# A change to a kernel

A Trainium2 kernel in raw Bass for eight cores. Each change is traced through the code before it is run; then its result is given, and at the end why.

## The inputs

From the reference program:

~~~python
D_MODEL = 1024
BATCH = 8
SEQ = 2048
DEPTH = 1
DEC_BATCH = 128
DEC_SEQ = 8
MIX_WIDTH = D_MODEL
GLA_WIDTH = MIX_WIDTH // 2
CONV_CH = MIX_WIDTH - GLA_WIDTH
GLA_HEADS = 4
GLA_DV = GLA_WIDTH // GLA_HEADS
GLA_DK = GLA_DV // 2
GLA_KW = GLA_HEADS * GLA_DK
GATE_RANK = 16
GATE_NORM = 16.0
GLA_CHUNK = 16
CONV_K = 3
D_FF = 4 * D_MODEL
N_MOD = 6
EPS = 1e-6
IN_SIZES = (GLA_KW, GLA_KW, GLA_WIDTH, GATE_RANK, GLA_WIDTH, CONV_CH, CONV_CH, CONV_CH)
D_IN_PROJ = 2 * GLA_KW + 2 * GLA_WIDTH + GATE_RANK + 3 * CONV_CH
def setup_inputs(seed: int = 0) -> dict:
    key = jax.random.key(seed)
    ks = jax.random.split(key, 24)
    nrm = lambda k, s, sc: jax.random.normal(k, s, jnp.float32) * sc
    return {
        "x_prompt": nrm(ks[0], (BATCH, SEQ, D_MODEL), 1.0),
        "x_sample": nrm(ks[1], (DEC_BATCH, DEC_SEQ, D_MODEL), 1.0),
        "state_gla": nrm(ks[2], (DEPTH, DEC_BATCH, GLA_HEADS, GLA_DK, GLA_DV), 0.3),
        "state_conv": nrm(ks[3], (DEPTH, DEC_BATCH, CONV_K - 1, CONV_CH), 1.0),
        "c_prompt": nrm(ks[4], (BATCH, D_MODEL), 1.0),
        "c_sample": nrm(ks[5], (DEC_BATCH, D_MODEL), 1.0),
        "w_ada": nrm(ks[6], (DEPTH, D_MODEL, N_MOD * D_MODEL), 0.5 * D_MODEL ** -0.5),
        "b_ada": nrm(ks[7], (DEPTH, N_MOD * D_MODEL), 0.02),
        "norm1_g": 1.0 + nrm(ks[8], (DEPTH, D_MODEL), 0.02),
        "w_in": nrm(ks[9], (DEPTH, D_MODEL, D_IN_PROJ), D_MODEL ** -0.5),
        "w_gate_up": nrm(ks[10], (DEPTH, GATE_RANK, GLA_KW), GATE_RANK ** -0.5),
        "b_gate": nrm(ks[11], (DEPTH, GLA_KW), 0.02),
        "gla_norm_g": 1.0 + nrm(ks[12], (DEPTH, GLA_WIDTH), 0.02),
        "w_conv": nrm(ks[13], (DEPTH, CONV_K, CONV_CH), CONV_K ** -0.5),
        "w_out": nrm(ks[14], (DEPTH, MIX_WIDTH, D_MODEL), MIX_WIDTH ** -0.5),
        "norm2_g": 1.0 + nrm(ks[15], (DEPTH, D_MODEL), 0.02),
        "w_up": nrm(ks[16], (DEPTH, D_MODEL, D_FF), D_MODEL ** -0.5),
        "w_down": nrm(ks[17], (DEPTH, D_FF, D_MODEL), D_FF ** -0.5),
        "final_g": 1.0 + nrm(ks[18], (D_MODEL,), 0.02),
    }
~~~

## The kernel

This version passes the check below. Parts that the changes do not touch are left out, as marked.

~~~python
from contextlib import ExitStack
import numpy as np
import ml_dtypes
import concourse.bass as bass
import concourse.mybir as mybir
from concourse.bass_utils import run_bass_kernel_spmd
F32 = mybir.dt.float32
BF16 = mybir.dt.bfloat16
AF = mybir.ActivationFunctionType
ALU = mybir.AluOpType
EPS = 1e-6
NCORES = 8
D = 1024
DIN = 3088
DFF = 4096
NE = 8
ESZ = DFF // NE
NT = 17
LAST = NT - 1
NX = 5
NB = 4
SPOS = 9
LAG = 3
NBLK = 9
NU = NBLK * NE
DT = NT + 4
VECS = (1, 0, 2, 4, 3, 5)
VEC_SLOT = {0: 0, 1: 1, 3: 2, 4: 3}
ADA_SLOT = (0, 1, 2, 0, 1, 2, 1, 2, 0, 1, 2, 0)
ADA_USE = [ADA_SLOT[:j + 1].count(ADA_SLOT[j]) for j in range(12)]
MOD_AT = {6: 6, 7: 7, 8: 9, 9: 8, 10: 10, 12: 11}
def V(apobj, dims):
    return bass.AP(apobj.tensor, apobj.offset, [list(apobj.ap[0])] + [list(d) for d in dims])
C_BG, C_WC, C_NG, C_GG, C_BA, C_EP, C_ES, C_SMT = 0, 2, 14, 30, 34, 82, 210, 338
NCF = 354
CB_ID, CB_MP, CB_MS, CB_SP, CB_SS = 0, 128, 256, 384, 640
NCB = 896
# ... lines 38 to 50 left out
    cb[:, CB_MS:CB_MS + 128] = (s <= t) & (s // 8 == t // 8)
    cb[:, CB_SP:CB_SP + 256] = (np.arange(256)[None, :] % 128 != 0)
    cb[:, CB_SS:CB_SS + 256] = (np.arange(256)[None, :] % 8 != 0)
    return cf, cb.astype(ml_dtypes.bfloat16)
def row_of(i):
    return i if i < SPOS else i - 1
def block_tiles(b):
    return [j for j in (2 * b, 2 * b + 1) if j < NT]
SEL_IN = {5: (10, 0), 6: (10, 1), 7: (11, 0), 8: (11, 1)}
def evac_after(u):
    d = u - LAG
    return d // NE if d >= 0 and d % NE == NE - 1 else None
def norms_in(u):
    b, e = u // NE, u % NE
    first, second = (2, 6) if b else (6, 7)
    if e in (first, second) and b + 1 < NBLK:
        j = 2 * (b + 1) + (e == second)
        if j < NT:
            return [NT + j]
    return []
def x_slot(n):
    return n if n < 7 else (n - 7) % NX
def x_use(n):
    return len([m for m in range(n + 1) if x_slot(m) == x_slot(n)])
def late_outs(k):
    return {5: (0, 1, None), 6: (2, 3, 4)}.get(k, (k - 2 if k > 6 else None, None, None))
def pe_order():
    yield "bT", 0
    yield "bT", 1
    yield "mod", 0
    yield "bT", 2
    yield "bT", 3
    yield "mod", 1
    yield "vpart", 0
    yield "mod", 2
    yield "vpart", 1
    yield "mod", 3
    yield "vpart", 2
    yield "vpart", 3
    yield "bgu", 0
    yield "bgu", 1
    for m in range(4):
        yield "bqk", m
    yield "r", 0
    yield "r", 1
    yield "att", 0
    yield "r", 2
    yield "r", 3
    yield "bH", 0
    yield "o", 0
    yield "kv", 0
    for c in (1, 2, 3):
        yield "bH", c
    yield "att", 1
    yield "oT", 0
    yield "T", 4
    yield "bC", 0
    yield "o", 1
    yield "kv", 1
    for c in (1, 2, 3):
        yield "bC", c
    yield "att", 2
    yield "oT", 1
    for k in range(NB, NT):
        head, mid, end = late_outs(k)
        yield "gz", k
        yield "H", k
        if head is not None:
            yield "out", head
        if k > NB:
            yield "att", k - 1
            yield "C", k
        yield "gu", k
        yield "v", k
        if k == NB:
            yield "o", 2
            yield "kv", 2
            yield "mod", 4
            yield "bB", 0
            yield "bB", 1
            yield "mod", 5
            yield "bB", 2
            yield "att", 3
# ... lines 134 to 155 left out
        if k in MOD_AT:
            yield "mod", MOD_AT[k]
        if k == NB:
            yield "B", k
# ... lines 160 to 180 left out
    yield "oT", LAST
    yield "up", 4
    yield "out", LAST
    yield "down", 0
    yield "down", 1
    for u in range(5, NU + LAG):
        if u < NU:
            yield "up", u
            for n in norms_in(u):
                if n < DT:
                    yield "T", n
        if u in SEL_IN:
            yield "sel", SEL_IN[u]
        yield "down", u - LAG
def vparts(q):
    return {0: [(-1, (0,)), (0, (0,)), (1, (0,)), (2, (0,))],
            1: [(-1, (1,)), (0, (1,)), (1, (1,)), (2, (1,)), (3, (0, 1))]}.get(q, [(j, (q,)) for j in range(-1, NB)])
def block_size(u):
    return 128 * len(block_tiles(u // NE))
def fills_of(u):
    return 4 * block_size(u) // 512
BANK = {"gz": 0, "gu": 0, "mod": 0, "v": 1, "oT": 1, "C": 2, "r": 3,
        "att": 4, "o": 4, "qk": 5, "kT": 5, "kv": 5, "B": 6, "T": 7, "H": 7}
UPS = (0, 1, 6, 7)
FIRST = (2, 3, 6, 7, 0)
def bank_uses():
    used, fills = {}, [0] * 8
    ring = [0]
    ring_first = [0]
    def use(key, bank):
        fills[bank] += 1
        used[key] = (bank, fills[bank])
    def next_up():
        ring[0] += 1
        return UPS[(ring[0] - 1) % 4]
    for what, i in pe_order():
        if what == "vpart":
            for j, quarters in vparts(i):
                if 0 in quarters:
                    use(("bgz", 0) if j < 0 else ("v", j), (2, 3, 1, 4, 5)[j + 1])
        elif what == "bgu":
            use((what, i), 6 + i)
        elif what in ("bqk", "bH", "bC", "bB") or (what == "r" and i < NB) or (what == "mod" and i in (4, 5)):
            use((what, i), FIRST[ring_first[0] % 5])
            ring_first[0] += 1
        elif what == "mod" and i < 4:
            use(("mod", i), 0)
        elif what == "bT":
            if i == NB - 1:
                for q in range(4):
                    use(("bT", q), 4 + q)
        elif what == "T":
            bank = 7 if i != NT else 2
            if i > NT + 1:
                bank = next_up()
            use(("T", i), bank)
        elif what == "sel":
            use(("sel", i), next_up() if i[0] >= 10 else {(4, 1): 3, (5, 1): 6}.get(i, 0))
        elif what == "out":
            use(("out", i, 0), 3 if i in (1, 3) else 2)
            use(("out", i, 1), 2 if i in (1, 3) else 3)
        elif what == "att":
            use(("kT", i), 5)
            use(("att", i), 4)
        elif what == "kvs":
            use((what, i), 0 if i == 6 else (5, 1)[i % 2])
        elif what == "up":
            for f in range(fills_of(i)):
                use(("up", i, f), next_up())
        elif what == "down":
            if i % NE == 0:
                for t in range(len(block_tiles(i // NE))):
                    for half in range(2):
# ... lines 254 to 257 left out
def build_program():
    nc = bass.Bass("TRN2", target_bir_lowering=False)
    def din(name, shape, dt=F32):
        return nc.dram_tensor(name, list(shape), dt, kind="ExternalInput").ap()
    def dout(name, shape):
        return nc.dram_tensor(name, list(shape), F32, kind="ExternalOutput").ap()
# ... lines 264 to 285 left out
    x1d = nc.dram_tensor("x1_spill", [NT * 128, D], F32, kind="Internal").ap()
    U = bank_uses()
    with ExitStack() as es:
        E = es.enter_context
        def sb(name, shape, dt=F32):
            return E(nc.sbuf_tensor(name, list(shape), dt))
        def sem(name):
            return E(nc.semaphore(name))
        wmix = sb("wmix", [128, 4224 + 5 * 4096 + 8192], BF16)
        wpre = sb("wpre", [128, 6 * 4096], BF16)
        late = sb("late", [128, 4096])
        w_vg = wmix[:, 0:4224].rearrange("p (k n) -> p k n", k=8)
        mix_chunk = [wmix[:, 4224 + 4096 * i:4224 + 4096 * (i + 1)] for i in range(7)]
        w_H, w_C, w_r, w_B, w_qk = [mix_chunk[i].rearrange("p (k n) -> p k n", k=8) for i in range(5)]
# ... lines 300 to 318 left out
        G = [sb("G_p", [128, D]), sb("G_s", [128, D])]
# ... lines 320 to 367 left out
        ss4 = sb("ss4", [128, 12])
        epsb = sb("epsb", [128, 1])
        eps_ap = epsb[:, 0:1]
        def flat(t):
            return t[:, :, :].rearrange("p a b -> p (a b)")
        aT = [flat(hT[0]), flat(hT[1]), flat(za).bitcast(BF16), flat(zb).bitcast(BF16), flat(hin).bitcast(BF16)]
        pb = [E(nc.psum_tensor(f"pb{i}", [128, 512], F32)) for i in range(8)]
        pbb = [p[:, :].bitcast(BF16) for p in pb]
        ident_b = cst_b[:, CB_ID:CB_ID + 128]
        in_cst, in_cst2, in_cT, in_brow, in_us = sem("in_cst"), sem("in_cst2"), sem("in_cT"), sem("in_b_row"), sem("in_u_s")
        in_ada = [sem(f"in_ada{i}") for i in range(3)]
        in_vg = [sem(f"in_w_vg{i}") for i in range(2)]
        in_H, in_C, in_r, in_B, in_qk = [sem(f"in_w_{n}") for n in ("H", "C", "r", "B", "qk")]
        in_wo = sem("in_w_out")
        in_up = [sem(f"in_up{e}") for e in range(NE)]
        in_dn = [sem(f"in_dn{e}") for e in range(NE)]
        in_x = [sem(f"in_x{i}") for i in range(NX + 2)]
        in_xfirst = [sem(f"in_xfirst{i}") for i in range(NB + 1)]
        out_x = [sem(f"out_x{i}") for i in range(NX + 2)]
        in_sg, in_fg = sem("in_sg"), sem("in_fg")
        out_gs, out_cs, out_cp, out_gp = sem("out_glas"), sem("out_convs"), sem("out_convp"), sem("out_glap")
        full = [sem(f"bank_full{i}") for i in range(8)]
        free = [sem(f"bank_free{i}") for i in range(8)]
        cleared, nbg_neg, c_exp, c_sig, c_silu = [sem(n) for n in ("cleared", "nbg_neg", "c_exp", "c_sig", "c_silu")]
        modpost, qm_clear = sem("modpost"), sem("qm_clear")
        tap_c, tap_b, z_first = sem("tap_c"), sem("tap_b"), sem("z_first")
        sq_done, ln_done, rstd_ready, mod_s = sem("sq_done"), sem("ln_done"), sem("rstd_ready"), sem("mod_s")
        xn_ready, xn_read = sem("xn_ready"), sem("xn_read")
        er_exp, er_ln, er_sig, srr_ready = sem("er_exp"), sem("er_ln"), sem("er_sig"), sem("srr_ready")
        z_a, z_b, z_ab, z_c, z_ready, u_shift, u_state = [sem(n) for n in ("z_a", "z_b", "z_ab", "z_c", "z_ready", "u_shift", "u_state")]
        el_ready, cum_ready, eq_ready, ek_ready = sem("el_ready"), sem("cum_ready"), sem("eq_ready"), sem("ek_ready")
        qin_ready = sem("qin_ready")
        qm_ready, qm_read, km_ready, sg_cast, sg_ready = [sem(n) for n in ("qm_ready", "qm_read", "km_ready", "sg_cast", "sg_ready")]
        o_sq, o_ln, o_rstd = sem("o_sq"), sem("o_ln"), sem("o_rstd")
        S_cast, T_ready = sem("S_cast"), sem("T_ready")
        x1_added, y_added, f_sq, f_ln, f_rstd, fin_done = [sem(n) for n in ("x1_added", "y_added", "f_sq", "f_ln", "f_rstd", "fin_done")]
        relu_done = sem("relu_done")
        y_last, f_half = sem("y_last"), sem("f_half")
        in_T, h2_ready, h2_scaled = [sem(f"in_T{i}") for i in range(2)], sem("h2_ready"), sem("h2_scaled")
        block = E(nc.Block())
        CONSTS_IN = 16 * 3
        def mod_bc(slot):
            return V(modT[:, slot, 0, 1:2], [[17, 8], [1, 16], [0, 8]])
        def by_seq(v):
            return v.rearrange("p (k s t) -> p k s t", k=8, s=16)
        def part(i):
            return slice(128 * i, 128 * (i + 1))
        def h_dst(n, kc):
            if n < NB:
                return hTb[:, kc, part(n)]
            if n < NT:
                return hT[n % 2][:, kc, :]
            j = n - NT
            return h2T[(j // 2) % 2][:, kc, (j % 2) * 128:(j % 2 + 1) * 128]
        def v_of(i):
            return v_b4[:, 512 * i:512 * (i + 1)] if i < NB else v_bf[i % 2]
        def sr_of(i):
            return f5[:, 512 * i:512 * (i + 1)] if i < NB else sr[i % 2]
        def er_of(i):
            return flat(hin) if i < NB and i % 2 else er[:, :]
        def mix_of(i, kc):
            return mixTb[:, kc, part(i)] if i < NB else mixT[i % 2][:, kc, :]
        def qin_of(i, hh):
            return qinb[hh][:, :, part(i)] if i < NB else qinz[hh]
        def kin_of(i):
            return kinb[:, :, part(i)] if i < NB else kin
        def eq_last(i, c):
            t = 512 * c + 128 * i + 127
            return eqb[:, t:t + 1] if i < NB else eq[i % 2][:, c, 127:128]
        def gates(i):
            return 1 if i < NB else i - NB + 2
        def qins(i):
            return 2 * (i - NB + 1)
        def conv_no(i):
            return i - NB + 1
        U_SHIFTS = LAST - NB + 1
        def h2_tile(j):
            return h2T[(j // 2) % 2][:, :, (j % 2) * 128:(j % 2 + 1) * 128]
        def transposed(n):
            return in_T[n % 2], 16 * len([m for m in range(DT, n + 1) if m % 2 == n % 2])
        def h2_count(j):
            return len([m for m in range(DT - NT, j + 1) if m != SPOS])
        RELU = {}
        FILLS = [(u, f) for u in range(NU) for f in range(fills_of(u))]
        for u, f in FILLS:
            RELU[u, f] = len(RELU) + 1
        def tensor_program(pe):
            def filled(key):
                pe.wait_ge(full[U[key][0]], U[key][1])
            def emptied(key):
                pe.wait_ge(free[U[key][0]], U[key][1])
            def take(key):
                b, n = U[key]
                if n > 1:
                    pe.wait_ge(free[b], n - 1)
                return b
            def group(b, out, lhsT, rhs, nk, signal=True):
                for kc in range(nk):
                    m = pe.matmul(out, lhsT=lhsT(kc), rhs=rhs(kc), start=(kc == 0), stop=(kc == nk - 1))
                if signal:
                    m.then_inc(full[b], 1)
            def by_feature(key, w, h):
                b = take(key)
                for j in range(4):
                    group(b, pb[b][:, j * 128:(j + 1) * 128], lambda kc: w[:, kc, j * 128:(j + 1) * 128],
                          lambda kc: h[:, kc, :], 8, j == 3)
            for what, i in pe_order():
                if what == "mod":
                    b = take(("mod", i))
                    pe.wait_ge(c_silu, 1)
                    a = ada[ADA_SLOT[i]]
# ... lines 479 to 482 left out
                                  lambda kc: scT[:, kc, :], 8, h == 3)
                    else:
                        group(b, pb[b][0:17, 0:512], lambda kc: scT[:, kc, :], lambda kc: a[:, kc, :], 8)
                elif what == "sel":
                    j, g = i
                    b = take(("sel", i))
                    emptied(("mod", j))
                    pe.wait_ge(in_brow, 64 if j >= 10 else 32)
                    esel = cst_f[0:18, C_EP:C_EP + 128] if g == 0 else cst_f[0:18, C_ES:C_ES + 128]
                    pe.matmul(pb[b][:, :], lhsT=esel, rhs=modc[j % 2][:, :], start=True, stop=True).then_inc(full[b], 1)
                elif what == "bT":
                    pe.wait_ge(in_cst, CONSTS_IN)
                    pe.wait_ge(xn_ready, i + 1)
                    for kc in range(8):
                        c0 = (kc % 2) * 512 + i * 128
                        t = pe.transpose(out=pbb[4 + kc // 2][:, c0:c0 + 128], in_=xn[i % 2][:, kc * 128:(kc + 1) * 128], identity=ident_b)
                        if i == NB - 1 and kc % 2:
                            t.then_inc(full[4 + kc // 2], 1)
                    if i < NB - 1:
                        t.then_inc(xn_read, 1)
                elif what == "T":
                    b = take(("T", i))
                    pe.wait_ge(in_cst, CONSTS_IN)
                    pe.wait_ge(xn_ready, i + 1)
                    for kc in range(8):
                        t = pe.transpose(out=pbb[b][:, kc * 128:(kc + 1) * 128], in_=xn[i % 2][:, kc * 128:(kc + 1) * 128],
                                         identity=ident_b)
                    t.then_inc(full[b], 1)
                elif what == "gz":
                    b = take(("gz", i))
                    pe.wait_ge(in_vg[1], 16)
                    if i == SPOS:
                        pe.wait_ge(mod_s, 1)
                    else:
                        emptied(("T", i))
                    group(b, pb[b][0:16, 0:128], lambda kc: w_vg[:, kc, 512:528], lambda kc: hT[i % 2][:, kc, :], 8)
                elif what == "vpart":
                    pe.wait_ge(in_vg[i // 2], 16)
                    emptied(("bT", i))
                    for j, quarters in vparts(i):
                        key = ("bgz", 0) if j < 0 else ("v", j)
                        b = take(key) if 0 in quarters else U[key][0]
                        for q in quarters:
                            for kc in (2 * q, 2 * q + 1):
                                if j < 0:
                                    m = pe.matmul(pb[b][0:16, :], lhsT=w_vg[:, kc, 512:528], rhs=hTb[:, kc, :], start=(kc == 0), stop=(kc == 7))
                                else:
                                    m = pe.matmul(pb[b][:, :], lhsT=h_dst(j, kc), rhs=w_vg[:, kc, 0:512], start=(kc == 0), stop=(kc == 7))
                        if i == 3:
                            m.then_inc(full[b], 1)
                elif what == "bgu":
                    b = take((what, i))
                    emptied(("bgz", 0))
                    pe.wait_ge(in_cst, CONSTS_IN)
                    pe.matmul(pb[b][:, :], lhsT=wg_sb[0:16, i * 128:(i + 1) * 128], rhs=gzb, start=True, stop=True).then_inc(full[b], 1)
                elif what in ("bqk", "bH", "bC", "bB"):
                    w, arrived = {"bqk": (w_qk, in_qk), "bH": (w_H, in_H), "bC": (w_C, in_C), "bB": (w_B, in_B)}[what]
                    pe.wait_ge(arrived, 16)
                    b = take((what, i))
                    group(b, pb[b][:, :], lambda kc: w[:, kc, i * 128:(i + 1) * 128], lambda kc: hTb[:, kc, :], 8)
                elif what == "H":
                    pe.wait_ge(in_H, 16)
                    by_feature(("H", i), w_H, hT[i % 2])
                elif what == "C":
                    pe.wait_ge(in_C, 16)
                    by_feature(("C", i), w_C, hT[i % 2])
                elif what == "B":
                    pe.wait_ge(in_B, 16)
                    by_feature(("B", i), w_B, hT[i % 2])
                elif what == "qk":
                    pe.wait_ge(in_qk, 16)
                    by_feature(("qk", i), w_qk, hT[i % 2])
                elif what == "gu":
                    b = take(("gu", i))
                    for c in range(2):
                        m = pe.matmul(pb[b][:, 128 + c * 128:256 + c * 128], lhsT=wg_sb[0:16, c * 128:(c + 1) * 128],
                                      rhs=gz_sb, start=True, stop=True)
                    m.then_inc(full[b], 1)
                elif what == "v":
                    b = take(("v", i))
                    group(b, pb[b][:, :], lambda kc: h_dst(i, kc), lambda kc: w_vg[:, kc, 0:512], 8)
                elif what == "r":
                    b = take(("r", i))
                    pe.wait_ge(in_r, 16)
                    group(b, pb[b][:, :], lambda kc: h_dst(i, kc), lambda kc: w_r[:, kc, :], 8)
                elif what == "att":
                    b = take(("kT", i))
# ... lines 570 to 579 left out
                    for h in range(4):
                        m = pe.matmul(pb[b][:, h * 128:(h + 1) * 128], lhsT=kin_of(i)[:, h // 2, :], rhs=qin_of(i, h % 2)[:, h // 2, :],
                                      start=True, stop=True)
                    m.then_inc(full[b], 1)
                elif what == "o":
# ... lines 585 to 591 left out
                    for h in range(4):
                        ocol = pb[b][:, h * 128:(h + 1) * 128]
                        m = pe.matmul(ocol, lhsT=attm[:, h, :], rhs=v_of(i)[:, h * 128:(h + 1) * 128], start=True, stop=False)
                        if i != SPOS:
                            m = pe.matmul(ocol, lhsT=qin_of(i, h % 2)[:, h // 2, :], rhs=S_bf[:, h // 2, :], start=False, stop=True)
                        else:
                            pe.wait_ge(qm_ready, h + 1)
# ... lines 599 to 603 left out
                elif what == "kv":
                    emptied(("kT", i))
                    b = take(("kv", i))
                    for h in range(4):
                        c, hh = h // 2, h % 2
                        m = pe.matmul(pb[b][hh * 64:(hh + 1) * 64, c * 128:(c + 1) * 128], lhsT=kin_tok[:, h * 64:(h + 1) * 64],
                                      rhs=v_of(i)[:, h * 128:(h + 1) * 128], start=True, stop=True)
                    m.then_inc(full[b], 1)
                elif what == "kvs":
                    b = take((what, i))
                    for q in (2 * i, 2 * i + 1):
                        pe.wait_ge(km_ready, q + 1)
                        for h in range(4):
                            c, hh = h // 2, h % 2
                            c0 = (q % 2) * 256 + c * 128
                            m = pe.matmul(pb[b][hh * 64:(hh + 1) * 64, c0:c0 + 128], lhsT=km[:, q % 8, h * 64:(h + 1) * 64],
                                          rhs=v_of(SPOS)[:, h * 128:(h + 1) * 128], start=True, stop=True)
                    m.then_inc(full[b], 1)
                elif what == "oT":
# ... lines 623 to 634 left out
                elif what == "up":
                    b8, e = i // NE, i % NE
                    T = block_size(i)
# ... lines 638 to 645 left out
                        if b8 == SPOS // 2:
                            pe.wait_ge(mod_s, 2)
                    per = 512 // T
                    for f in range(fills_of(i)):
                        b = take(("up", i, f))
                        for q in range(per):
                            fc = f * per + q
                            group(b, pb[b][:, q * T:(q + 1) * T], lambda kc: wup_sb[e][:, kc, fc * 128:(fc + 1) * 128],
                                  lambda kc: h2T[b8 % 2][:, kc, 0:T], 8, q == per - 1)
                elif what == "down":
                    b8, e = i // NE, i % NE
                    T = block_size(i)
                    if b8 == 0:
                        pe.wait_ge(in_dn[e], 16)
                    for f in range(fills_of(i)):
                        emptied(("up", i, f))
                    parts = [(i, t, half) for t in range(len(block_tiles(b8))) for half in range(2)]
                    if i == NU - 2:
                        parts = [(i, 0, 0)]
                    elif i == NU - 1:
                        parts = [(i, 0, 0), (i - 1, 0, 1), (i, 0, 1)]
                    for u, t, half in parts:
                        e = u % NE
                        key = ("down", b8, t, half)
                        b = take(key) if e == 0 else U[key][0]
                        for kc in range(4):
                            m = pe.matmul(pb[b][:, :], lhsT=aT[u % 5][:, kc * T + t * 128:kc * T + t * 128 + 128],
                                          rhs=wdn_sb[e][:, kc, half * 512:(half + 1) * 512],
                                          start=(e == 0 and kc == 0), stop=(e == NE - 1 and kc == 3))
                        if e == NE - 1:
                            m.then_inc(full[b], 1)
        def act_order():
            yield "silu", 0
            for n in range(4):
                yield "sq", n
            yield "bT", 1
            yield "bT", 3
            yield "sq", 4
            yield "bgz", 0
            yield "v", 0
            yield "bgu", 0
            yield "v", 1
            yield "bln", 0
            yield "v", 2
            yield "beq", 0
            yield "v", 3
            yield "r", 0
            yield "r", 1
            yield "kT", 0
            yield "r", 2
            yield "r", 3
            yield "bH", 0
            yield "bH", 1
            yield "o", 0
            yield "bH", 2
            yield "bH", 3
            yield "kT", 1
            yield "oT", 0
            yield "o", 1
            yield "kT", 2
            yield "oT", 1
            for k in range(NB, NT):
                if k > NB:
                    yield "oT", k - 2
                yield "gz", k
                yield "H", k
                if k == SPOS:
                    yield "sg_cast", 0
                if k == LAST:
                    yield "sq", NT + 1
                if k > NB:
                    yield "kT", k - 1
                yield "gu", k
# ... lines 719 to 760 left out
        def scalar_program(act):
            def filled(key):
                act.wait_ge(full[U[key][0]], U[key][1])
            def emptied(key):
                act.wait_ge(free[U[key][0]], U[key][1])
            fins = 0
            for what, i in act_order():
# ... lines 768 to 776 left out
                    filled(("sel", i))
                    b = U["sel", i][0]
                    if j == 10 and g == 0:
                        emptied(("out", LAST, 0))
                        emptied(("out", LAST, 1))
                    act.activation(out=G[g][:, (j % 2) * 512:(j % 2 + 1) * 512], in_=pb[b][:, :], func=AF.Copy).then_inc(free[b], 1)
                elif what == "sg_cast":
                    act.wait_ge(in_sg, 16)
                    for g in range(4):
                        act.activation(out=Ssbf[:, 4 * g:4 * g + 4, :, :], in_=sg[:, 4 * g:4 * g + 4, :, :], func=AF.Copy).then_inc(sg_cast, 1)
                elif what == "sq":
                    c = 3 * (i % 2)
                    if i <= NB:
                        act.wait_ge(in_xfirst[i], 16)
                    else:
                        act.wait_ge(in_x[x_slot(i)], 16 * (x_use(i) - (x_slot(i) <= NB)))
                    if i == 0:
                        act.wait_ge(cleared, 1)
                    elif i == NB + 1:
                        filled(("bT", 3))
                    elif 1 < i < NB + 1:
                        act.wait_ge(xn_read, i - 1)
                    elif i >= DT + 2:
                        act.wait_ge(*transposed(i - 2))
                    elif i > 1:
                        filled(("T", i - 2))
                    act.activation(out=xn[i % 2][:, :], in_=xr[x_slot(i)], func=AF.Square, accum_out=ss[:, c:c + 1]).then_inc(sq_done, 1)
                    act.wait_ge(sq_done, i + 1)
                    act.activation(out=ss[:, c + 1:c + 2], in_=ss[:, c:c + 1], func=AF.Ln, scale=1.0 / D, bias=eps_ap).then_inc(ln_done, 1)
                    act.wait_ge(ln_done, i + 1)
                    act.activation(out=ss[:, c + 2:c + 3], in_=ss[:, c + 1:c + 2], func=AF.Exp, scale=-0.5).then_inc(rstd_ready, 1)
                elif what == "bT":
                    b = U["bT", i][0]
                    act.wait_ge(modpost, 2 * i + 2)
                    emptied(("mod", i))
                    filled(("bT", i))
                    for kc in (2 * i, 2 * i + 1):
                        a = act.activation(out=hTb[:, kc, :], in_=pbb[b][:, (kc % 2) * 512:(kc % 2 + 1) * 512], func=AF.Identity,
                                           scale=modT[:, 0, kc, 0:1], bias=modT[:, 1, kc, 0:1])
                    a.then_inc(free[b], 1)
                elif what == "bgz":
                    filled((what, i))
                    b = U[what, i][0]
                    act.activation(out=gzb, in_=pb[b][0:16, :], func=AF.Copy).then_inc(free[b], 1)
                elif what == "bgu":
                    act.wait_ge(nbg_neg, 1)
                    for c in range(2):
                        filled(("bgu", c))
                        b = U["bgu", c][0]
                        act.activation(out=elb[:, 512 * c:512 * (c + 1)], in_=pb[b][:, :], func=AF.Exp,
                                       scale=-1.0, bias=nbg[:, c:c + 1]).then_inc(free[b], 1)
                elif what == "bln":
                    emptied(("bgu", 0))
                    emptied(("bgu", 1))
                    act.activation(out=elb, in_=elb, func=AF.Ln, bias=1.0).then_inc(el_ready, 1)
                elif what == "beq":
                    act.wait_ge(cum_ready, 1)
                    act.activation(out=eqb, in_=cumb, func=AF.Exp, scale=-1.0 / 16).then_inc(eq_ready, 1)
                    act.activation(out=ekb, in_=cumb, func=AF.Exp, scale=1.0 / 16).then_inc(ek_ready, 1)
                elif what == "km":
                    emptied(("kT", SPOS))
                    if i == 0:
                        act.wait_ge(x1_added, 2 * SPOS)
                        act.wait_ge(in_cst2, 32)
                    if i >= 4:
                        filled(("kvs", i - 4))
                    for q in (2 * i, 2 * i + 1):
                        act.activation(out=km[:, q % 8, :], in_=kin_tok, func=AF.Copy,
                                       scale=cst_f[:, C_SMT + q:C_SMT + q + 1]).then_inc(km_ready, 1)
                elif what == "bH":
                    filled((what, i))
                    b = U[what, i][0]
                    act.activation(out=z_b4[:, i, :], in_=pb[b][:, :], func=AF.Copy).then_inc(free[b], 1)
                elif what == "gz":
                    filled(("gz", i))
                    act.activation(out=gz_sb, in_=pb[0][0:16, 0:128], func=AF.Copy).then_inc(free[0], 1)
# ... lines 853 to 926 left out
                elif what == "relu":
                    for f in range(fills_of(i)):
# ... lines 929 to 936 left out
                        else:
                            emptied(("up", *FILLS[n - 3]))
                        act.activation(out=rl[(n - 1) % 2], in_=pb[b][:, :], func=AF.Relu).then_inc(relu_done, 1)
                elif what == "fin" and i == LAST:
                    x = xr[x_slot(NT + i)]
                    act.wait_ge(fin_done, LAST - 1)
                    act.wait_ge(y_added, 2 * LAST + 1)
                    act.activation(out=xn[0][:, 0:512], in_=x[:, 0:512], func=AF.Square, scale=1.0 / 32, accum_out=ss[:, 0:1]).then_inc(f_sq, 1)
                    act.wait_ge(f_sq, LAST + 1)
                    act.activation(out=ss[:, 1:2], in_=ss[:, 0:1], func=AF.Identity, bias=eps_ap).then_inc(f_half, 1)
                    act.wait_ge(y_last, 1)
                    act.activation(out=xn[0][:, 512:1024], in_=x[:, 512:1024], func=AF.Square, scale=1.0 / 32, accum_out=ss[:, 2:3]).then_inc(f_sq, 1)
                    act.wait_ge(f_sq, LAST + 2)
                    act.wait_ge(f_half, 1)
                    act.activation(out=ssf[:, 1:2], in_=ss[:, 2:3], func=AF.Ln, bias=ss[:, 1:2]).then_inc(f_ln, 1)
                    act.wait_ge(f_ln, LAST + 1)
                    act.activation(out=ssf[:, 2:3], in_=ssf[:, 1:2], func=AF.Exp, scale=-0.5).then_inc(f_rstd, 1)
                elif what == "fin":
                    c = 3 * (i % 2)
                    x = xr[x_slot(NT + i)]
                    last = max(n for n in range(NT, min(NT + 2 * (i // 2) + 4, 2 * NT)) if n % 2 == 0)
                    if last < DT:
                        filled(("T", last))
                    else:
                        act.wait_ge(*transposed(last))
                    act.wait_ge(y_added, 2 * (i + 1))
                    if i >= 2:
                        act.wait_ge(fin_done, i - 1)
                    act.activation(out=xn[0][:, :], in_=x, func=AF.Square, accum_out=ssf[:, c:c + 1]).then_inc(f_sq, 1)
                    act.wait_ge(f_sq, i + 1)
                    act.activation(out=ssf[:, c + 1:c + 2], in_=ssf[:, c:c + 1], func=AF.Ln, scale=1.0 / D, bias=eps_ap).then_inc(f_ln, 1)
                    act.wait_ge(f_ln, i + 1)
                    act.activation(out=ssf[:, c + 2:c + 3], in_=ssf[:, c + 1:c + 2], func=AF.Exp, scale=-0.5).then_inc(f_rstd, 1)
        def dve_order():
            yield "silu", 0
            yield "xn", 0
            yield "xn", 1
            yield "xn", 2
            yield "xn", 3
            for q in range(4):
                yield "modc", q
                yield "modpost", q
                if q % 2 == 0:
                    yield "bT", q
            yield "xn", 4
            yield "bscan", 0
            for m in range(4):
                yield "bqk", m
            yield "r", 0
            yield "r", 1
            yield "att", 0
            yield "r", 2
            yield "r", 3
            yield "S", 0
            yield "og", 0
            yield "att", 1
            yield "T", 4
            yield "bC", 0
            yield "bC", 1
            yield "S", 1
            yield "bC", 2
            yield "og", 1
            yield "bC", 3
            yield "att", 2
            for c in range(4):
                yield "bz", c
            for k in range(NB, NT):
                head, mid, end = late_outs(k)
                if k == NB:
                    yield "scan", k
                    yield "S", 2
                    yield "modc", 4
                    yield "bB", 0
                    yield "og", 2
                    yield "bB", 1
                    yield "modc", 5
                    yield "bB", 2
                    yield "att", 3
                    yield "bB", 3
# ... lines 1016 to 1088 left out
        def vector_program(dve):
            def filled(key):
                dve.wait_ge(full[U[key][0]], U[key][1])
            def emptied(key):
                dve.wait_ge(free[U[key][0]], U[key][1])
            tmp_read = [None, None]
            def take_tmp(half):
                if tmp_read[half]:
                    dve.wait_ge(*tmp_read[half])
            for what, i in dve_order():
# ... lines 1099 to 1105 left out
                elif what == "modc":
                    filled(("mod", i))
                    b = U["mod", i][0]
                    if i < 4:
                        for v in range(2):
# ... lines 1111 to 1122 left out
                elif what == "modpost":
                    slot, kcs, last = (0, slice(2 * i, 2 * i + 2), i) if i < 4 else (2, slice(0, 8), 7)
                    n = kcs.stop - kcs.start
                    c0 = C_NG + slot * 4 + kcs.start
                    emptied(("mod", last))
                    if i == 4:
                        emptied(("mod", last - 1))
                    dve.tensor_scalar(out=modT[:, slot, kcs, :], in0=modT[:, slot, kcs, :], scalar1=1.0, scalar2=None,
                                      op0=ALU.add).then_inc(modpost, 1)
# ... lines 1132 to 1139 left out
                elif what == "T" and i >= DT:
                    dve.wait_ge(modpost, 10)
                    for j in (8, 9):
                        emptied(("mod", j))
                    dve.wait_ge(*transposed(i))
                    if i == NT + SPOS:
                        for half in range(2):
                            take_tmp(half)
                            tmp_read[half] = (mod_s, 2)
                        dve.tensor_tensor(out=by_seq(tmpG[:, :]), in0=h2_tile(SPOS).rearrange("p k (s t) -> p k s t", s=16), in1=mod_bc(2),
                                          op=ALU.mult).then_inc(h2_scaled, 1)
                    else:
                        for kc in range(8):
                            d = dve.tensor_scalar(out=h_dst(i, kc), in0=h_dst(i, kc), scalar1=modT[:, 2, kc, 0:1],
                                                  scalar2=modT[:, 3, kc, 0:1], op0=ALU.mult, op1=ALU.add)
                        d.then_inc(h2_ready, 1)
                elif what == "T":
                    b = U["T", i][0]
                    dve.wait_ge(modpost, 8 if i < NT else 10)
                    for j in (2, 3):
                        emptied(("mod", j if i < NT else 6 + j))
                    if i > NT + 3:
                        filled(("up", NE * ((i - NT) // 2 - 2) + NE - 1, 1))
                    filled(("T", i))
                    sc, sh = (0, 1) if i < NT else (2, 3)
                    if i in (SPOS, NT + SPOS):
                        for half in range(2):
                            take_tmp(half)
                            tmp_read[half] = (mod_s, 1 if i < NT else 2)
                        dve.tensor_tensor(out=by_seq(tmpG[:, :]), in0=by_seq(pbb[b]), in1=mod_bc(sc), op=ALU.mult).then_inc(free[b], 1)
                    else:
                        for kc in range(8):
                            d = dve.tensor_scalar(out=h_dst(i, kc), in0=pbb[b][:, kc * 128:(kc + 1) * 128], scalar1=modT[:, sc, kc, 0:1],
                                                  scalar2=modT[:, sh, kc, 0:1], op0=ALU.mult, op1=ALU.add)
                        d.then_inc(free[b], 1)
                elif what == "bT":
                    b = U["bT", i][0]
                    dve.wait_ge(modpost, 2 * i + 2)
                    emptied(("mod", i))
                    filled(("bT", i))
                    for kc in (2 * i, 2 * i + 1):
                        d = dve.tensor_scalar(out=hTb[:, kc, :], in0=pbb[b][:, (kc % 2) * 512:(kc % 2 + 1) * 512], scalar1=modT[:, 0, kc, 0:1],
                                              scalar2=modT[:, 1, kc, 0:1], op0=ALU.mult, op1=ALU.add)
                    d.then_inc(free[b], 1)
                elif what == "bscan":
                    dve.wait_ge(el_ready, 1)
                    dve.wait_ge(in_cst2, 32)
                    for q in range(4):
                        d = dve.tensor_tensor_scan(out=cumb[:, 256 * q:256 * (q + 1)], data0=cst_b[:, CB_SP:CB_SP + 256],
                                                   data1=elb[:, 256 * q:256 * (q + 1)], initial=0.0, op0=ALU.mult, op1=ALU.add)
                    d.then_inc(cum_ready, 1)
                elif what == "bqk":
                    filled((what, i))
                    b = U[what, i][0]
                    c = i % 2
                    if i < 2:
                        dve.wait_ge(eq_ready, 1)
                        dve.wait_ge(cleared, 7)
                        for hh in range(2):
                            ps = slice(hh * 64, (hh + 1) * 64)
                            d = dve.scalar_tensor_tensor(out=qinb[hh][ps, c, :], in0=pb[b][ps, :], scalar=0.125,
                                                         in1=eqb[ps, 512 * c:512 * (c + 1)], op0=ALU.mult, op1=ALU.mult)
                        d.then_inc(free[b], 1)
                    else:
                        dve.wait_ge(ek_ready, 1)
                        dve.tensor_tensor(out=kinb[:, c, :], in0=pb[b][:, :], in1=ekb[:, 512 * c:512 * (c + 1)], op=ALU.mult).then_inc(free[b], 1)
                elif what == "bC":
                    filled((what, i))
                    emptied(("bH", i))
                    b = U[what, i][0]
                    dve.tensor_tensor(out=u_b4[:, i, :], in0=pb[b][:, :], in1=z_b4[:, i, :], op=ALU.mult).then_inc(free[b], 1)
                elif what == "bz":
                    dve.wait_ge(tap_c, i + 1)
                    dve.scalar_tensor_tensor(out=z_b4[:, i, 1:512], in0=u_b4[:, i, 0:511], scalar=wc[:, 1, i:i + 1], in1=z_b4[:, i, 1:512],
                                             op0=ALU.mult, op1=ALU.add).then_inc(tap_b, 1)
                    dve.wait_ge(tap_b, i + 1)
                    dve.scalar_tensor_tensor(out=z_b4[:, i, 2:512], in0=u_b4[:, i, 0:510], scalar=wc[:, 0, i:i + 1], in1=z_b4[:, i, 2:512],
# ... lines 1217 to 1311 left out
                elif what == "sqr":
                    T = block_size(i)
                    for f in range(fills_of(i)):
                        b = U["up", i, f][0]
                        n = RELU[i, f]
                        dve.wait_ge(relu_done, n)
                        dve.scalar_tensor_tensor(out=aT[i % 5][:, f * 512:(f + 1) * 512], in0=pb[b][:, :], scalar=0.0,
                                                 in1=rl[(n - 1) % 2], op0=ALU.max, op1=ALU.mult).then_inc(free[b], 1)
# ... lines 1320 to 1412 left out
        def gpsimd_program(pool):
            def filled(key):
                pool.wait_ge(full[U[key][0]], U[key][1])
            def emptied(key):
                pool.wait_ge(free[U[key][0]], U[key][1])
            def load_ada(j):
                if j == 8:
                    filled(("out", NB - 1, 1))
                elif j >= 3:
                    filled(("mod", max(m for m in range(j) if ADA_SLOT[m] == ADA_SLOT[j])))
                pool.dma_start(out=pre_chunk[ADA_SLOT[j]], in_=w_ada[j]).then_inc(in_ada[ADA_SLOT[j]], 16)
            for what, i in pool_order():
# ... lines 1425 to 1537 left out
                elif what == "load":
# ... lines 1539 to 1543 left out
                    elif i == ("up", 3):
                        filled(("mod", 11))
                    elif i in (("dn", 0), ("dn", 1)):
                        filled(("mod", 9 + e))
                    elif i == ("up", 4):
                        filled(("H", LAST))
# ... lines 1550 to 1574 left out
            def filled(key):
                sp.wait_ge(full[U[key][0]], U[key][1])
            def emptied(key):
                sp.wait_ge(free[U[key][0]], U[key][1])
# ... lines 1579 to 1591 left out
            def store_x1(j):
                sp.wait_ge(x1_added, 2 * (j + 1))
                sp.dma_start(out=x1d[j * 128:(j + 1) * 128, :], in_=xr[x_slot(j)]).then_inc(out_x[x_slot(j)], 16)
            def transpose(n):
                sp.wait_ge(xn_ready, n + 1)
                filled(("up", NE * ((n - NT) // 2 - 2) + NE - 1, 1))
                sp.dma_start_transpose(out=h2_tile(n - NT), in_=xn[n % 2][:, :]).then_inc(in_T[n % 2], 16)
            def load_brow(j):
                sp.dma_start(out=modc[j % 2][17:18, :], in_=b_row[:, j * 512:(j + 1) * 512]).then_inc(in_brow, 16)
# ... lines 1601 to 1672 left out
_CACHE = {}
# ... lines 1674 to 1728 left out
~~~

## The check

Each version is built for the chip and then run in the instruction-level simulator with its race detector on. The run must end, and the outputs must be finite and agree with the reference within bounds. A version can fail by a data race, a semaphore race, a deadlock, NaN or inf, wrong values, a read of memory that it has not written, or a refusal by the build. The simulator fills memory that was never written with NaN and refuses most reads of bytes that still belong to an earlier tile. The race detector takes semaphore waits and drains, with what follows from them, as order. Queue order serves between TensorE's matmuls and transposes, except in the row-tile case below; on another engine it does not order a compute instruction's write after an earlier compute instruction's read, whatever the distance. It also counts as data races, when nothing orders them, two engines on one PSUM bank and 32-partition quadrant, reads included; two matmuls from different row tiles of one tiling mode into one bank and quadrant; and two Pool instructions in which different Q7 cores both read or both write the same 16 partitions, the cores being counted from each operand's start partition. A wait on an engine's compute instruction covers its earlier compute instructions. Most reads of SBUF or PSUM bytes last written under another tensor's name are refused, padding included.

## Change 1, to the kernel above

~~~diff
--- before.py
+++ after.py
@@ -84,6 +84,7 @@
     yield "vpart", 0
     yield "mod", 2
     yield "vpart", 1
+    yield "warm", 40
     yield "mod", 3
     yield "vpart", 2
     yield "vpart", 3
@@ -214,6 +215,8 @@
         ring[0] += 1
         return UPS[(ring[0] - 1) % 4]
     for what, i in pe_order():
+        if what == "warm":
+            continue
         if what == "vpart":
             for j, quarters in vparts(i):
                 if 0 in quarters:
@@ -401,7 +404,7 @@
         o_sq, o_ln, o_rstd = sem("o_sq"), sem("o_ln"), sem("o_rstd")
         S_cast, T_ready = sem("S_cast"), sem("T_ready")
         x1_added, y_added, f_sq, f_ln, f_rstd, fin_done = [sem(n) for n in ("x1_added", "y_added", "f_sq", "f_ln", "f_rstd", "fin_done")]
-        relu_done = sem("relu_done")
+        relu_done, bT_half = sem("relu_done"), sem("bT_half")
         y_last, f_half = sem("y_last"), sem("f_half")
         in_T, h2_ready, h2_scaled = [sem(f"in_T{i}") for i in range(2)], sem("h2_ready"), sem("h2_scaled")
         block = E(nc.Block())
@@ -516,7 +519,13 @@
                     else:
                         emptied(("T", i))
                     group(b, pb[b][0:16, 0:128], lambda kc: w_vg[:, kc, 512:528], lambda kc: hT[i % 2][:, kc, :], 8)
+                elif what == "warm":
+                    emptied(("mod", 2))
+                    for n in range(i):
+                        pe.matmul(pb[0][:, 256:512], lhsT=h_dst(0, 0), rhs=w_vg[:, 0, 0:256], start=True, stop=True)
                 elif what == "vpart":
+                    if i == 3:
+                        pe.wait_ge(bT_half, 1)
                     pe.wait_ge(in_vg[i // 2], 16)
                     emptied(("bT", i))
                     for j, quarters in vparts(i):
@@ -810,10 +819,10 @@
                     act.wait_ge(modpost, 2 * i + 2)
                     emptied(("mod", i))
                     filled(("bT", i))
-                    for kc in (2 * i, 2 * i + 1):
+                    for kc in (2 * i, 2 * i + 1) if i < 3 else (6,):
                         a = act.activation(out=hTb[:, kc, :], in_=pbb[b][:, (kc % 2) * 512:(kc % 2 + 1) * 512], func=AF.Identity,
                                            scale=modT[:, 0, kc, 0:1], bias=modT[:, 1, kc, 0:1])
-                    a.then_inc(free[b], 1)
+                    a.then_inc(free[b] if i < 3 else bT_half, 1)
                 elif what == "bgz":
                     filled((what, i))
                     b = U[what, i][0]
@@ -976,7 +985,7 @@
             for q in range(4):
                 yield "modc", q
                 yield "modpost", q
-                if q % 2 == 0:
+                if q != 1:
                     yield "bT", q
             yield "xn", 4
             yield "bscan", 0
@@ -1177,7 +1186,7 @@
                     dve.wait_ge(modpost, 2 * i + 2)
                     emptied(("mod", i))
                     filled(("bT", i))
-                    for kc in (2 * i, 2 * i + 1):
+                    for kc in (2 * i, 2 * i + 1) if i < 3 else (7,):
                         d = dve.tensor_scalar(out=hTb[:, kc, :], in0=pbb[b][:, (kc % 2) * 512:(kc % 2 + 1) * 512], scalar1=modT[:, 0, kc, 0:1],
                                               scalar2=modT[:, 1, kc, 0:1], op0=ALU.mult, op1=ALU.add)
                     d.then_inc(free[b], 1)
~~~

### Trace

1. The hunks, in order.
 - pe_order: `yield "warm", 40` between `"vpart", 1` and `"mod", 3`.
 - bank_uses: `"warm"` is skipped, so it has no fill number.
 - Semaphores: a new `bT_half`.
 - tensor_program: a `warm` branch of 40 matmuls into `pb[0][:, 256:512]`, reading hTb and w_vg, and a wait on `bT_half` before vpart 3.
 - scalar_program `bT`: for i = 3 only kc = 6, and the increment goes to `bT_half` instead of `free[7]`.
 - dve_order: `q != 1`, so DVE also gets `bT` 3.
 - vector_program `bT`: for i = 3 only kc = 7, incrementing `free[b]`.

2. Fill numbers of bank 0 around the warm matmuls. `use(("mod", i), 0)` holds for i < 4. The entries before the warm step are mod 0, 1 and 2, plus vpart 0 and 1. For vpart 0, `vparts(0)` lists j = -1, 0, 1, 2 and takes banks 2, 3, 1, 4. For vpart 1 only j = 3 has quarter 0, which takes bank 5. Bank 0 therefore has mod 0, 1, 2 as fills 1, 2, 3, and mod 3 is fill 4. `emptied(("mod", 2))` is `free[0] >= 3`. Mod 3 then does `take`, which also waits for `free[0] >= 3`. With `continue` in bank_uses and no `then_inc` in the branch, the counts agree.

3. Can a warm matmul overwrite mod 2 before it is read, or spoil mod 3? DVE's modc 2 frees the bank; its instructions are partly left out, but `free[0]` reaching 3 is the handshake that mod 3 itself relies on. Mod 3 follows on the same queue; the Trainium skill's tensor engine page states that matmuls start and complete in program order. Mod 3's groups open with `start=(kc == 0)`, which overwrites, and its signal comes after all 40 warm writes. DVE reads bank 0 only after `full[0]` reaches 4. This closes.

4. Are the warm operands legal and written? `h_dst(0, 0)` is `hTb[:, 0, 0:128]`, bf16, 128 columns. It is written by DVE's bT 0 (kc 0 and 1). PE has passed `emptied(("bT", 0))` in vpart 0, that is `free[4] >= 1`. `w_vg[:, 0, 0:256]` is covered by `in_vg[0]`, waited in vpart 0 as `in_vg[i // 2]`. The output is 256 fp32 columns, 1 KiB, inside one bank, at columns 256 to 511. M = 128 and K = 128, so there is no row tile. This closes.

5. Could the new wait deadlock? Warm needs modc 2 on DVE, which is reached after modc 0, modpost 0, bT 0, modc 1 and modpost 1. DVE's bT 0 needs `full[4]` (from the bT transposes, issued before mod 1) and mod 0. Modc 2 needs `full[0] >= 3`, set by mod 2, which PE issues before vpart 1 and the warm step. Vpart 1 itself needs ACT's bT 1, which waits for `modpost >= 4`, from modpost 1. No edge points back to the warm step, so no cycle appears.

6. The split of bT 3: which count reaches which waiter? DVE order is now modc 3, modpost 3, then bT 3. DVE's bT 3 waits for `modpost >= 8` (its own four modposts, two increments each), `emptied(("mod", 3))` and `filled(("bT", 3))`. It writes `hTb[:, 7, :]` and increments `free[7]` once. ACT's bT 3 makes the same three waits, writes `hTb[:, 6, :]` and increments `bT_half` once. For i = 0, 1, 2 the loops and increments are the old ones: DVE 0 and 2, ACT 1. `free[7]` still rises by one for this fill, so later counts of bank 7 hold.

7. Does PE wait for both halves? Vpart 3 has `pe.wait_ge(bT_half, 1)` and then `emptied(("bT", 3))`, `free[7] >= 1`. Vpart 3 uses quarter 3, kc = 6 and 7, for j = -1 to 3; vparts 0 to 2 use other quarters. So kc 6 and 7 are read only behind both waits. The next writer of bank 7 is `("bgu", 1)`, with `6 + i` = 7, and PE reaches it after vpart 3, so ACT's read of bank 7 has finished too. This closes. `bT_half` has one increment and one wait, so it is no semaphore race.

8. Are the two halves of bT 3 kept apart on PSUM? `use(("bT", q), 4 + q)` gives bank 7 for q = 3. The transposes place kc at `pbb[4 + kc // 2]` with column `(kc % 2) * 512`: kc = 6 at bf16 columns 0 to 511 and kc = 7 at 512 to 1023, which are both inside the 2 KiB of `pb[7]`. ACT reads `pbb[7][:, 0:512]` and DVE reads `pbb[7][:, 512:1024]`. All 128 partitions, hence all four quadrants, are read by both engines. What orders them?

9. ACT's waits are on `modpost`, `free[0]` and `full[7]`; DVE's are on the same three. ACT's `bT_half` is awaited only by PE at vpart 3. DVE's `free[7]` is awaited by PE, and no printed ACT wait precedes ACT's bT 3 read with it. On ACT, `bT` 3 directly follows `bT` 1, with only bT 1's increment of `free[5]` between. On DVE, bT 3 directly follows modpost 3. The last event either needs includes modpost 3, so both are released at nearly the same moment and each streams 512 elements. Nothing puts one read after the other.

10. Does disjoint column range help? The Trainium skill's PSUM page says that two engines on the same bank and quadrant collide even at disjoint columns, and lists a ScalarE read with a VectorE read among the pairs that raise the error. The check counts two engines on one bank and quadrant, reads included, as a data race. Earlier, bT 3 was read by ACT alone, and the other bT fills sit in banks 4, 5 and 6, each with one reader. The pair is therefore a conflict that the split creates.

11. Is anything else met earlier? The SBUF writes of the halves go to different kc rows of hTb. ACT's `sq` 4 comes after its bT 3 and DVE's `xn` 4 after its own, which leaves their order as it was apart from the added work. Parts of act_order and dve_order are left out, but the entries around bT 3 are printed. The warm matmuls touch bank 0 only, between mod 2's evacuation and mod 3.

12. Weighing: the warm block, the counts and PE's join of both halves hold. The one fault is ACT and DVE reading bank 7 together at bT 3, with no wait between them on any schedule. The forecast is a data race reported on that PSUM bank, before any value is compared.

Verdict before the run: it fails with a data race (chance of passing: 3 in 100).

### Result

The version failed with a data race.

~~~text
PsumBankConflict: PSUM bank conflict (core 0): DVE READ(pb7) and the earlier Activation READ(pb7) both use PSUM bank 7, partitions 0-31, and nothing orders them: the earlier instruction is Activation instruction #18 and engine DVE is only synchronized with Activation instructions through #17.
Prior Instruction I-7984 : ACT Activation out=[dt.bfloat16@h2T_set+3072:[[4096, 128], [1, 512]]] in=[dt.bfloat16@pb7_set:[[1024, 128], [1, 512]], dt.float32@modT_set+238:[[544, 128], [1, 1]], dt.float32@modT_set+102:[[544, 128], [1, 1]], 0] func=ActivationFunctionType.Identity  update:S[bT_half]++1
Current Instruction I-9584 : DVE TensorScalarPtr out=[dt.bfloat16@h2T_set+3584:[[4096, 128], [1, 512]]] in=[dt.bfloat16@pb7_set+512:[[1024, 128], [1, 512]], dt.float32@modT_set+119:[[544, 128], [1, 1]], dt.float32@modT_set+255:[[544, 128], [1, 1]]] op0=AluOpType.mult reverse0=False op1=AluOpType.add reverse1=False apply_transpose=False is_tensor_scalar_addr=False is_scalar_tensor_tensor=False is_tensor_tensor_scan=False negate_second_output=False  update:S[bank_free7]++1
~~~

## Trying a fix

Steps 8 to 10 found it. ACT instruction #18, incrementing `bT_half`, and the DVE instruction incrementing `bank_free7` read pb7 unordered; DVE has seen ACT only through #17. DVE needs a wait on `bT_half`, an existing signal, which keeps both engines' shares.

~~~diff
--- before.py
+++ after.py
@@ -1187,4 +1187,6 @@
                     emptied(("mod", i))
                     filled(("bT", i))
+                    if i == 3:
+                        dve.wait_ge(bT_half, 1)
                     for kc in (2 * i, 2 * i + 1) if i < 3 else (7,):
                         d = dve.tensor_scalar(out=hTb[:, kc, :], in0=pbb[b][:, (kc % 2) * 512:(kc % 2 + 1) * 512], scalar1=modT[:, 0, kc, 0:1],
~~~

ACT's kc = 6 read now completes before DVE's kc = 7 read starts. No cycle appears: ACT needs `modpost >= 8` and `free[0] >= 4`, both raised by DVE before its bT 3, and `full[7]`, raised by PE earlier. Counts are unchanged, and `free[7]` now implies both halves are finished. The remaining risk is a fault around the warm matmuls in left-out lines, which the first report could have hidden; it looks small. Chance of passing: 93 in 100.

The patched version passed the check.

The run confirms that the added `bT_half` wait orders the two bank 7 reads; the patched version was not run on a chip. The patch cures the fault and keeps both shares and the warm block, but gives up the overlap of the two reads. Giving each engine two quadrants of both kc would let the reads overlap without a conflict, but each engine would then read all 1,024 bf16 columns, as ACT alone did before the split; this was not run. The forecast guessed at left-out lines: modc's increment of `free[0]` and a second one of `modpost` are not printed.

## Why change 1 failed

The deciding rule comes from the check and the Trainium skill's PSUM page: two engines on one bank and quadrant collide, reads and disjoint columns included. In the starting kernel ACT alone read the bank 7 fill of `("bT", 3)`.

A chip would be harmed when the reads overlap: the page measured ScalarE read with VectorE read raising the error, and says that colliding readers mostly get wrong data. Overlap here is likely, as modpost 3 releases both; not run.

The trace in hindsight. The forecast was right, and by the right cause. Steps 8 to 10 decided it, and they hold. Step 2's list of the entries before the warm step leaves out the `bT` steps, whose fills are in banks 4 to 7 and do not change bank 0's count. The result confirms the pair named in step 9, with ACT first in the report. The warm block of steps 2 to 5, the bank counts and PE's wait on both halves remain in the patched version, so its pass bears them out in the simulator. Step 3 relied on the partly left-out modc branch for the increment of `free[0]`, and step 6 on an unseen second increment of `modpost`. No second fault was named.

To carry over. When the evacuation of one PSUM bank is split between ScalarE and VectorE, look for waits that order the two reads, directly or through another engine, wherever they touch the same 32-partition quadrant; a consumer that waits for both halves does not order them, and disjoint columns do not separate them, while different quadrants or banks do.
